# A change to a kernel

A Trainium2 kernel in raw Bass. Each change is traced through the code before it is run; then its result is given, and at the end why.

## The inputs

From the reference program:

~~~python
D_MODEL = 1024
BATCH = 1
SEQ = 512
DEPTH = 1
D_MIX = 2 * D_MODEL
D_CONV = D_MIX // 2
D_LRU = D_MIX - D_CONV
CONV_GROUPS = 8
LRU_HEADS = 8
LRU_HEAD_DIM = D_LRU // LRU_HEADS
CONV_KERNEL = 31
SHORT_CONV = 4
LRU_C = 8.0
D_IN = 3 * D_CONV + 2 * D_LRU
EPS = 1e-6
N_META = 16
GRID_W = 64
Q_BLOCK = 128
ROPE_THETA = 10000.0
MLA_HEADS = 4
Q_LORA = 256
KV_LORA = 128
NOPE_DIM = 128
ROPE_DIM = 64
V_DIM = 128
QK_DIM = NOPE_DIM + ROPE_DIM
GQA_HEADS = 4
GQA_KV_HEADS = 2
GQA_DIM = 128
AXIAL_HALF = GQA_DIM // 2
MLA_WIDTH = MLA_HEADS * V_DIM
GQA_WIDTH = GQA_HEADS * GQA_DIM
MIX_WIDTH = MLA_WIDTH + GQA_WIDTH
IN_SPLITS = (Q_LORA, KV_LORA, ROPE_DIM, GQA_HEADS * GQA_DIM, GQA_KV_HEADS * GQA_DIM, GQA_KV_HEADS * GQA_DIM)
IN_COLS = sum(IN_SPLITS)
IN_OFFSETS = tuple(int(o) for o in np.cumsum(IN_SPLITS)[:-1])
N_EXPERTS = 32
TOP_K = 4
D_FF = D_MODEL
SWIGLU_LIMIT = 7.0
SWIGLU_ALPHA = 1.702
RMS_EPS = 1e-6
LN_EPS = 1e-5
DEEPNORM_ALPHA = (2.0 * DEPTH) ** 0.25
def setup_inputs(seed=0):
    out = dict(first_inputs(seed))
    for name, value in second_inputs(seed + 1).items():
        if name != "x":
            out[name + "_2"] = value
    return out
def setup_inputs(seed=0):
    import zlib
    import numpy as np
    out = dict(_drawn_inputs(seed))
    spreads = {}
    factors = {'dw_b': 4.444,
     'cln_b': 6.888,
     'pw2_b': 3.803,
     'br': 8.0,
     'bi': 4.67,
     'g_q_a_2': 4.67,
     'g_q_gqa_2': 5.606,
     'g_k_gqa_2': 5.089,
     'b_router_2': 3.538,
     'b_gate_up_2': 8.0,
     'b_down_2': 6.41,
     'ln2_b_2': 2.853}
    for name, (base, spread) in spreads.items():
        noise = np.random.default_rng([zlib.crc32(name.encode()), seed]).standard_normal(out[name].shape)
        drawn = base * np.exp(spread * noise) if base else spread * noise
        out[name] = __import__('jax').numpy.asarray(drawn.astype(out[name].dtype))
    for name, factor in factors.items():
        out[name] = (out[name] * factor).astype(out[name].dtype)
    return out
~~~

## The kernel

This version passes the check below. Parts that the changes do not touch are left out, as marked.

~~~python
from contextlib import ExitStack
import math
import concourse.bass as bass
from concourse import mybir
F32 = mybir.dt.float32
F32R = mybir.dt.float32r
I32 = mybir.dt.int32
U32 = mybir.dt.uint32
ALU = mybir.AluOpType
ACT = mybir.ActivationFunctionType
AX = mybir.AxisListType
P = 128
D = 1024
# ... lines 14 to 24 left out
E = 32
TOPK = 4
HM = 4
NOPE, ROPE = 128, 64
# ... lines 29 to 32 left out
HALF_SLOTS = P // 2
BIG = 16
LOOPS = BIG - 2
BEFORE_LATE = E - 2
# ... lines 37 to 53 left out
ROWS = {"gate_b": 0, "final_g": 1024, "ln_emb_g": 2048, "ln_emb_b": 3072, "ln1_g": 4096, "ln1_b": 5120, "g_qk": 6144,
# ... lines 55 to 65 left out
T_IN = -1
T_GATE = T_IN + N_IN - 1
T_PW2 = T_GATE + N_GATE + 1
T_OUT = T_PW2 + N_PW2
T_IN2 = T_OUT + N_OUT
T_Q = T_IN2 + N_IN2
T_KV = T_Q + N_Q
T_O = T_KV + N_KV
N_PHASE1 = T_O + N_O
EXPERT_TILES = 12
SLOTS = 6
CHUNKS = 2 * EXPERT_TILES
SPLITS = 6
# ... lines 79 to 96 stand in the diff
ADDED = [sum(max(x - 1, 0) for x in FIRST_TAPS[:j]) for j in range(9)]
class Steps:
    def __init__(self, eng, sem):
        self.eng, self.sem, self.n = eng, sem, 0
    def go(self, ins):
        self.n += 1
        ins.then_inc(self.sem, 1)
    def wait(self):
        self.eng.wait_ge(self.sem, self.n)
    def link(self, ins):
        self.go(ins)
        self.wait()
def program(nc, a, out, h1_dram, y_dram):
    slot_rows = nc.dram_tensor("slot_rows", (E * T + P, 2), F32, kind="Internal").ap()
    list_dram = nc.dram_tensor("late_list", (2, LIST), I32, kind="Internal").ap()
    with ExitStack() as ctx:
        sems = {}
        def sig(name):
            if name not in sems:
                sems[name] = ctx.enter_context(nc.semaphore(name))
            return sems[name]
        def sb(name, shape, dt=F32):
            return ctx.enter_context(nc.sbuf_tensor(name, shape, dt))
        ps = ctx.enter_context(nc.psum_tensor("ps", [P, 8, 512], F32))
# ... lines 121 to 123 left out
        qk_rows = sb("qk_rows", [P, 2 * P + E])
        small = sb("small", [P, 512])
# ... lines 126 to 147 left out
        def cst(name, lo=0, hi=None, p=P):
            o, n = CONST[name]
            return const[0:p, o + lo:o + (n if hi is None else hi)]
        class Area:
            def __init__(self, at=0):
                self.at = at
            def take(self, *shape, of=None, base=R_FROM):
                n = math.prod(shape)
                assert self.at + n <= ARENA, (self.at, n)
                v = arena[:, self.at:self.at + n] if of is None else of[:, self.at - base:self.at - base + n]
                self.at += n
# ... lines 159 to 178 left out
        assert m1.at <= FILL_AT
# ... lines 180 to 211 left out
        assert m2.at <= KD * T
# ... lines 213 to 217 left out
        AT_H = m2.at
# ... lines 219 to 221 left out
        kgT_lo = [Area(m2.at - D + g * L).take(L, of=arena_r) for g in range(2)]
        m2.take(32)
        after_h = m2.at
        hz = [xTs, aTs, m2.take(2, KD, P, of=arena_r), m2.take(2, KD, P, of=arena_r), hTm]
        m2.take(P - 48)
        at_z = m2.at
# ... lines 228 to 257 left out
        ysb = m3.take(D)
# ... lines 259 to 263 left out
        assert m3.at <= AT_H - KD * E
# ... lines 265 to 282 left out
        both_halves = m3.take(HALF_SLOTS)
# ... lines 284 to 301 left out
        def col(name, n=None):
# ... lines 303 to 307 left out
            return small[:, o:o + n]
# ... lines 309 to 327 left out
        idx_g, idx_s, gate_s = slots[:, 0:1].bitcast(I32), slots[:, 2:3].bitcast(I32), slots[:, 3:4]
# ... lines 329 to 371 left out
        AT_A, AT_B, AT_C, AT_QP = 0, LC, LC + TC, 2 * LC + TC
# ... lines 373 to 383 left out
        def both_rows(tt, e):
            ident = cst("ident")
            return tt(eo[:], ident[:, bass.ds(e, 1)].to_broadcast([P, P]), ident[:, bass.ds(e + E, 1)].to_broadcast([P, P]),
                      ALU.add).then_inc(sig("eo_ready"), 1)
        def half_rows(e):
            own = cst("ident")[:, bass.ds(e, 2 * E)].rearrange("p (a b) -> p a b", b=E)[:, :, 0:1].to_broadcast([P, 2, HALF_SLOTS])
# ... lines 390 to 396 left out
        def by_chunk_of(x, small):
            return x if small else x.rearrange("p (k n) -> p k n", k=2)
# ... lines 399 to 453 left out
        def wait_alone(eng, sem, value):
            eng.wait_ge(sig("list_ready"), 1)
            eng.wait_ge(sem, value)
            eng.wait_ge(sig("list_ready"), 2)
        block = ctx.enter_context(nc.Block())
        @block.sync
        def _(sp):
# ... lines 461 to 497 left out
            for n in range(N_IN2):
                g, kk = n // 2, n % 2
                lo, w = ((0, 448), (448, 512), (960, 512))[g]
                load(T_IN2 + n, tile(T_IN2 + n)[:, 0:4 * w].rearrange("p (k n) -> p k n", k=4),
                     a["w_in_2"][kk * 512:(kk + 1) * 512, lo:lo + w].rearrange("(k p) n -> p k n", p=P))
# ... lines 503 to 508 left out
            def expert_tile(j, e):
                x = ring[:, j % SLOTS, :] if j % SLOTS < RING1 else ext[:, j % SLOTS - RING1, :]
                if j < 8:
                    half, g = j // 4, j % 4
                    src = a["w_gate_up_2"][bass.ds(e, 1), g * 256:(g + 1) * 256, half * D:(half + 1) * D]
                else:
                    src = a["w_down_2"][bass.ds(e, 1), (j - 8) * 256:(j - 7) * 256, :]
                rows = "o (k p) n -> p (o k) n" if j < 8 else "o (p k) n -> p (o k) n"
                sp.dma_start(x.rearrange("p (k n) -> p k n", k=2), src.rearrange(rows, p=P)).then_inc(tile_ready[j % SLOTS], 16)
# ... lines 518 to 525 left out
            def slot_free(it, before, j):
# ... lines 527 to 530 left out
                wait_alone(sp, sig("lo_ready"), sp.to_reg(it.pairs + (LEAD + j + 1)))
            def item_tiles(it, before):
                e = sp.value_load(eint[0:1, bass.ds(it.i, 1)], min_val=0, max_val=E - 1)
# ... lines 534 to 537 left out
            item_tiles(big_item(0), first_item())
            with sp.Fori(0, LOOPS) as k:
                item_tiles(small_item(k), big_item(k))
                item_tiles(big_item(k + 1), small_item(k))
            item_tiles(small_item(LOOPS), big_item(LOOPS))
# ... lines 543 to 546 left out
            wait_alone(sp, sig("lo_ready"), late_item(n_late).pairs)
            sp.wait_ge(sig("rows_added"), 1)
            for t in range(TC):
                sp.dma_start(ybuf[t], y_dram[t * P:(t + 1) * P, :]).then_inc(sig(f"side{t}_in"), 16)
# ... lines 551 to 558 left out
        def _(pool):
# ... lines 560 to 587 left out
            for j in range(KD):
                for q in range(1, FIRST_TAPS[j]):
                    at = ADDED[j] + q - 1
                    pool.wait_ge(sig("tap_made"), MADE[j] + q + 1)
                    if at > 0:
                        pool.wait_ge(sig("tap_added"), at)
                    G.tensor_tensor(vc[:, j, :], vc[:, j, :], tap_out[:, at % 4, :], ALU.add).then_inc(sig("tap_added"), 1)
            pool.wait_ge(sig("slots_stored"), 32)
            pool.wait_ge(sig("u_taken"), N_IN)
            pool.dma_start(gate1[:], a["rows"][:, ROWS["gate_b"]:ROWS["gate_b"] + D].partition_broadcast(P)).then_inc(sig("gateb_in"), 16)
            pool.dma_start(x2[:], a["x"].rearrange("(t p) d -> p t d", p=P)).then_inc(sig("xtok_in"), 16)
            pool.wait_ge(sig("pw2_ready"), 2 * N_PW2)
            pool.dma_start(rows1.rearrange("p a b -> p (a b)"),
                           a["rows"][:, ROWS["final_g"]:ROWS["final_g"] + 3 * D].partition_broadcast(P)).then_inc(sig("rows1_in"), 16)
            pool.dma_start(h[0:META, TC, :], a["meta_tokens_2"][:, :]).then_inc(sig("meta_in"), 16)
            def load_rows(dst, name, n, signal):
                pool.dma_start(dst, a["rows"][:, ROWS[name]:ROWS[name] + n].partition_broadcast(P)).then_inc(signal, 16)
# ... lines 605 to 611 stand in the diff
            load_rows(ln_rows[:, 1, :], "ln1_b", D, sig("ln_rows_in"))
            for q in range(2):
                pool.dma_start(bgu_raw[q * E:(q + 1) * E, :], a["b_gate_up_2"][:, :]).then_inc(sig("bgu_in"), 16)
            nc.gpsimd.memset(bgu_raw[2 * E:, :], 0.0).then_inc(sig("pads_zero"), 1)
            pool.wait_ge(sig("pads_zero"), 3)
            for q in range(3):
                pool.dma_start(bdown_raw[q * E:(q + 1) * E, :], a["b_down_2"][:, :]).then_inc(sig("bias_in"), 16)
            nc.gpsimd.memset(bdown_raw[3 * E:, :], 0.0).then_inc(sig("pads_zero"), 1)
            pool.wait_ge(sig("pads_zero"), 4)
            nc.gpsimd.memset(xe, 0.0).then_inc(sig("pads_zero"), 1)
            pool.wait_ge(sig("pads_zero"), 5)
            pool.wait_ge(sig("o_used"), 5)
            nc.gpsimd.memset(gm4[:, :, 3 * E:], 0.0).then_inc(sig("pads_zero"), 1)
# ... lines 625 to 627 left out
            for t in range(TC):
                pool.dma_start(y_dram[t * P:(t + 1) * P, :], h1[:, t, :]).then_inc(sig("y_begun"), 16)
            load_rows(ln_rows[:, 0, :], "ln2_g", D, sig("ln_rows_in"))
            load_rows(ln_rows[:, 1, :], "ln2_b", D, sig("ln_rows_in"))
            pool.wait_ge(sig("pads_zero"), 6)
            pool.wait_ge(sig("h1_stored"), 16 * TC)
            last_token = pool.to_reg(T - 1)
            last_slot = pool.to_reg(E * T - 1)
            def gather(rows):
                nc.gpsimd.indirect_dma_start(out=xe[0:rows.shape[0], :], out_offset=None, in_=h1_dram, in_offset=bass.IndirectOffsetOnAxis(rows, 0),
                                             bounds_check=last_token, oob_is_err=False).then_inc(sig("gathered"), 16)
            def store_pairs(lo, hi):
                for j in range(lo, hi):
                    nc.gpsimd.indirect_dma_start(out=slot_rows, out_offset=bass.IndirectOffsetOnAxis(row_at[:, j:j + 1], 0), in_=pair_rows[:, j, :],
                                                 in_offset=None, bounds_check=last_slot, oob_is_err=True).then_inc(sig("slots_stored"), 16)
            pool.wait_ge(sig("idx0_ready"), 1)
            gather(idx_first[:, 0:1])
# ... lines 645 to 650 left out
            pst.link(G.tensor_scalar(over, if4, float(T), None, ALU.mult))
            pst.link(G.tensor_tensor(place, place, over, ALU.add))
            pst.link(G.tensor_copy(row_at[:], place))
            pool.wait_ge(sig("slots_made"), 3)
            store_pairs(0, 2)
            pool.wait_ge(sig("idx0_ready"), 3)
            pool.dma_start(slot_s, slot_first[:]).then_inc(sig("slot_s_in"), 16)
            store_pairs(2, 8)
            pool.wait_ge(sig("idx0_ready"), 4)
            pool.wait_ge(sig("xt_ps"), 2)
            gather(idx_first[:, 1:2])
            pool.wait_ge(sig("list_ready"), 2)
# ... lines 663 to 670 stand in the diff
                for lo in range(0, dst.shape[0], n):
                    pool.dma_start(dst[lo:lo + n, :], slot_rows[bass.ds(b, n), :]).then_inc(signal, 16)
            def item_rows(it, before_small):
# ... lines 674 to 691 stand in the diff
                if it.next_small:
                    half_rows(e)
                else:
                    both_rows(nc.gpsimd.tensor_tensor, e)
            words = mkt.rearrange("p a e -> p (a e)")
            part = lambda at, n: words[:, at:at + n]
            more = part(0, 8 * E).rearrange("p (b e) -> p b e", b=8)
            lim, rest, upto, shifted, start, mine = (part(8 * E + q * E, E) for q in range(6))
            late_pair = part(0, 2 * E).rearrange("p (w e) -> p w e", w=2)
            at_part = cst("tok", 0, 1)
            def late_counts():
                pst.link(G.tensor_scalar(lim, large, float(HALF_SLOTS), float(HALF_SLOTS), ALU.mult, ALU.add))
                pst.link(G.tensor_tensor(rest, count, lim, ALU.subtract))
                for n in range(8):
                    pst.go(G.tensor_scalar(more[:, n, :], rest, float(n * HALF_SLOTS), None, ALU.is_gt))
# ... lines 707 to 711 left out
            def late_starts():
# ... lines 713 to 717 left out
                assert a_ is shifted
                pst.link(G.tensor_tensor(start, shifted, rest, ALU.subtract))
                pst.link(G.tensor_scalar(mine, start, at_part, None, ALU.is_le))
            def late_entries():
# ... lines 722 to 724 left out
                pst.link(G.tensor_scalar(start, start, -float(HALF_SLOTS), None, ALU.mult))
# ... lines 726 to 731 left out
            def late_rows():
                pst.link(G.tensor_scalar(upto[:, 0:1], at_part, float(HALF_SLOTS), None, ALU.mult))
                pst.link(G.tensor_tensor(late_pair[:, 1, 0:1], late_pair[:, 1, 0:1], upto[:, 0:1], ALU.add))
                pst.link(G.tensor_copy(late_i.bitcast(I32), late_pair[:, :, 0]))
                for w in range(2):
                    pool.dma_start(list_dram[w:w + 1, :].rearrange("o l -> l o"), late_i[0:LIST, w:w + 1].bitcast(I32)).then_inc(sig("late_in"), 16)
            def late_stored():
                pool.wait_ge(sig("late_in"), 32)
                for w, dst in enumerate((eint, bint)):
                    pool.dma_start(dst[0:1, E:E + LIST], list_dram[w:w + 1, :]).then_inc(sig("late_in"), 16)
            def late_loaded():
                pool.wait_ge(sig("late_in"), 64)
                G.tensor_scalar(nint[0:1, :], shifted[0:1, E - 1:E], 2.0, None, ALU.add).then_inc(sig("list_ready"), 1)
# ... lines 745 to 751 stand in the diff
                    item_rows(big_item(k + 1), True)
            two_items(0, 2)
            late_counts()
            two_items(2, 4)
            late_starts()
            two_items(4, 6)
            late_entries()
            two_items(6, 8)
            late_rows()
            two_items(8, 9)
            late_stored()
            two_items(9, 10)
            late_loaded()
            two_items(10, LOOPS)
            item_rows(small_item(LOOPS, True), False)
            pool.wait_ge(sig("list_ready"), 3)
            n_late = pool.value_load(nint[0:1, 0:1], min_val=2, max_val=LIST)
            n_items = n_late + BEFORE_LATE
            with pool.Fori(1, n_late) as j:
                item_rows(late_item(j), True)
# ... lines 772 to 779 left out
        def _(pe):
# ... lines 781 to 801 left out
            def attention(pe):
                mm = nc.tensor.matmul
                def scores(u):
# ... lines 805 to 817 left out
                    if hh < HM:
                        first, part = qpT[qt][-1] if hh >= qpT[qt][-1][0] else qpT[qt][0]
                        j = hh - first
                        for kr in (krT, krT_lo):
                            for dst, kk in keys:
                                i = mm(dst, part[:, j // 2, j % 2, :], kr[:, kk], start=False, stop=(kr is krT_lo))
# ... lines 824 to 873 left out
            def experts(pe):
                def running(lo, hi, lhs, cols, start, stop):
                    return mm(ps[:, 3 if lo < TC else 2, lo % TC * E:(lo % TC + hi - lo) * E], cst(lhs), cols, start=start, stop=stop)
# ... lines 877 to 903 left out
                def run(it):
# ... lines 905 to 910 left out
                    def pair(p, banks, lhs, k, start, stop, within, between):
                        step = 1 if p < 8 else 2
                        for n_ in range(2):
                            c = 2 * p + n_
                            pe.wait_ge(sig("hi_ready"), it.pairs * 2 + (c + 1))
                            m = product(c, banks, lhs, k + step * n_, 0, 0, start and n_ == 0, False)
                            if not it.small:
# ... lines 918 to 921 left out
                            if n_ == 0 and within is not None:
                                within()
                        if between is not None:
                            between()
                        pe.wait_ge(sig("lo_ready"), it.pairs + (LEAD + p + 1))
# ... lines 927 to 940 left out
                    def turn_sum(half):
                        pe.wait_ge(sig("comb"), it.at * 2 + (half + 1))
                        if half == 1:
                            pe.wait_ge(sig("act_ready"), i * 2 + 1)
                        for o in range(2):
                            for k in range(4):
                                at = (o * 4 + k) * HALF_SLOTS
                                m = mm(ps[:, 6, at:at + HALF_SLOTS], comb[:, k // 2 * 2 + o, k % 2 * P:(k % 2 + 1) * P], both_halves, start=True, stop=True)
# ... lines 949 to 957 left out
                    if it.small:
# ... lines 959 to 969 left out
                        pe.wait_ge(sig("y_ready"), i + 0)
# ... lines 971 to 978 left out
                    if it.rows is None:
# ... lines 980 to 982 left out
                    if it.rows is None:
# ... lines 984 to 987 left out
                    if it.rows is None:
# ... lines 989 to 995 left out
                    if it.rows is not None:
                        pe.wait_ge(sig("y_ready"), i + 0)
# ... lines 998 to 1006 left out
                run(first_item())
                with pe.Fori(0, LOOPS) as k:
                    run(big_item(k))
                    run(small_item(k))
                run(big_item(LOOPS))
                run(small_item(LOOPS, True))
                pe.wait_ge(sig("list_ready"), 3)
                n_late = pe.value_load(nint[0:1, 0:1], min_val=2, max_val=LIST)
                n_items = n_late + BEFORE_LATE
                with pe.Fori(1, n_late) as j:
                    run(late_item(j))
# ... lines 1018 to 1020 left out
                def rows_so_far(t, lo, hi):
                    pe.wait_ge(sig(f"side{t}_in"), 16 * (2 * N_MOD // 4 + 1))
                    for q in range(lo, hi):
# ... lines 1024 to 1030 left out
                wait_alone(pe, sig("y_ready"), n_items + 0)
# ... lines 1032 to 1036 left out
                wait_alone(pe, sig("y_ready"), n_items + 1)
# ... lines 1038 to 1347 left out
        def _(act):
# ... lines 1349 to 1354 left out
            A(lam_e, lam_abs, ACT.Exp, scale=-1.0).then_inc(sig("c_sig"), 1)
# ... lines 1356 to 1363 left out
            A(rep[:, 1, :], rep[:, 0, :], ACT.Exp, scale=-0.5).then_inc(sig("rstd"), 1)
            def lru_act(j):
# ... lines 1366 to 1375 left out
                st.go(A(s, r, ACT.Tanh, scale=rate[:, j:j + 1]))
                nc.scalar.preload_act_table_set("natural_log_exp_and_others")
                A(al, r, ACT.Exp, scale=nrate[:, j:j + 1]).then_inc(sig("a_ready"), 1)
# ... lines 1379 to 1383 left out
                A(r, r, ACT.Exp, scale=0.5, bias=cst("hln2")).then_inc(sig("mult"), 1)
# ... lines 1385 to 1394 left out
            def weights_high(s):
# ... lines 1396 to 1400 left out
                A(split_parts(s)[0][:, c_], tile(ring_tile(s))[:, c_], ACT.Copy).then_inc(sig("w_hi"), 1)
            def short_start(j):
                if j >= 2:
                    act.wait_ge(sig("xs"), j - 1)
                st.link(A(lxb[:, j % 2, STAPS - 1:], ps[:, 2 * (j % 2), :], ACT.Copy))
                if j >= 2:
                    act.wait_ge(sig("ylru"), j - 1)
                A(xs[:, j % 2, :], lxb[:, j % 2, 0:T], ACT.Identity, scale=ch("sc_w", j * STAPS), bias=ch("sc_b", j)).then_inc(sig("xs_begun"), 1)
            act.wait_ge(sig("pads_zero"), 2)
            for g in range(2):
                act.wait_ge(sig("vectors"), 4 + g)
                for k in range(4 * g, 4 * g + 4):
                    A(hT[:, k, :], hT[:, k, :], ACT.Identity, scale=gain[:, k:k + 1], bias=shift[:, k:k + 1]).then_inc(sig("hT"), 1)
                for k in range(4 * g, 4 * g + 4):
                    act.wait_ge(sig("hT"), k + 1)
                    A(hT_hi[k], hT[:, k, :], ACT.Copy).then_inc(sig("hT_hi"), 1)
                weights_high(-N_INR + g)
            for n in range(18):
# ... lines 1419 to 1423 left out
                if n < KD:
                    for q in range(FIRST_TAPS[n]):
                        src, w = v[:, n, q:q + T], ch("dw_w", n * TAPS + q)
                        if q == 0:
                            act.wait_ge(sig("u_taken"), n + 1)
                            A(vc[:, n, :], src, ACT.Identity, scale=w, bias=ch("dw_b", n)).then_inc(sig("tap_made"), 1)
                        else:
                            at = ADDED[n] + q - 1
                            if at >= 4:
                                act.wait_ge(sig("tap_added"), at - 3)
                            A(tap_out[:, at % 4, :], src, ACT.Copy, scale=w).then_inc(sig("tap_made"), 1)
# ... lines 1435 to 1438 left out
            for k in range(4, KD):
                act.wait_ge(sig("ylru"), KD)
                A(ylru_hi[k], ylru[:, k, :], ACT.Copy).then_inc(sig("parts_hi"), 1)
# ... lines 1442 to 1450 left out
            A(rep[:, 1, :], rep[:, 0, :], ACT.Exp, scale=-0.5).then_inc(sig("rstd"), 1)
# ... lines 1452 to 1454 left out
            for k in range(KD):
                act.wait_ge(sig("v_pass"), 2 * KD + k + 1)
                A(vc_hi[k], vc[:, k, :], ACT.Copy).then_inc(sig("v_act"), 1)
            gate_sig(N_IN - 1)
            weights_high(1)
            for n in range(N_PW2):
                for m in (2 * n, 2 * n + 1):
# ... lines 1462 to 1464 left out
                    A(scs_hi[m], scs[:, m, :], ACT.Copy).then_inc(sig("parts_hi"), 1)
                weights_high(n + 2)
            split_done(act, N_PW2 - 1)
            for k in range(4):
                A(ylru_hi[k], ylru[:, k, :], ACT.Copy).then_inc(sig("parts_hi"), 1)
# ... lines 1470 to 1476 left out
            def h_rstd(i):
# ... lines 1478 to 1481 left out
                A(emb_rstd[0:r, t:t + 1], emb_ln[0:r, t:t + 1], ACT.Exp, scale=-0.5).then_inc(sig("emb_rstd"), 1)
            def h_out(i):
                t = ORDER[i]
                for q in range(2):
                    act.wait_ge(sig("hT2_ps"), max(2 * i + q + 1, 2))
                    A(hz[t][:, 0, 4 * q:4 * q + 4, :], turned_h(i, q), ACT.Copy).then_inc(sig("hT2"), 1)
            def z_out(unit):
# ... lines 1489 to 1492 left out
                A(z[0:r, t, :], ps[0:r, Z_BANK[unit], 0:wd], ACT.Copy).then_inc(sig("z"), 1)
            def z_rstd(unit):
# ... lines 1495 to 1497 left out
                st.link(A(z_ln[:, c_], z_ss[:, c_], ACT.Ln, scale=1.0 / P, bias=cst("eps6")))
                A(z_ss[:, c_], z_ln[:, c_], ACT.Exp, scale=-0.5).then_inc(sig("z_rstd"), 1)
            def a_out(o):
# ... lines 1501 to 1504 left out
                if t < TC:
                    for k in range(2):
                        st.go(A(qanT[:, k, tk], ps[:, 0, k * P:(k + 1) * P], ACT.Copy, scale=ch("g_q_a", k)))
                st.link(A(kvanT[:, tk], ps[:, 0, 2 * P:2 * P + r], ACT.Copy, scale=ch("g_kv_a")))
                A(krT[:, tk], ps[:, 0, 3 * P:3 * P + r], ACT.Copy).then_inc(sig("turned"), 1)
            def b_out(t):
                act.wait_ge(sig("turned_ps"), AT_B + t + 1)
                A(qgT[:, :, t * P:(t + 1) * P], ps[:, 1, :].rearrange("p (h n) -> p h n", h=4), ACT.Copy).then_inc(sig("turned"), 1)
            def c_out(t):
                r = rows_of(t)
                act.wait_ge(sig("turned_ps"), AT_C + t + 1)
                A(kgT[:, :, t * P:t * P + r], ps[:, 2 + t % 2, 0:256].rearrange("p (h n) -> p h n", h=2)[:, :, 0:r], ACT.Copy).then_inc(sig("turned"), 1)
# ... lines 1517 to 1572 left out
            for j in range(HM):
                act.wait_ge(sig("qkn_ps"), j + 1)
                A(qnT[:, j, :], ps[:, BANK_QN[j], :], ACT.Copy).then_inc(sig("qkn"), 1)
            def values_out(t):
                r = rows_of(t)
                act.wait_ge(sig("vm_ps"), t + 1)
                A(vm[0:r, t, :], ps[0:r, BANK_QN[t] if t < TC else 2, :], ACT.Copy).then_inc(sig("vm"), 1)
            for t in range(LC):
                c_out(t)
                if t < HM:
                    act.wait_ge(sig("qkn_ps"), HM + t + 1)
                    A(knT[:, t, 0:T], ps[:, BANK_QN[t], :], ACT.Copy).then_inc(sig("qkn"), 1)
# ... lines 1585 to 1587 left out
            A(knT[:, :, T:L], ps[:, 3, 0:HM * META].rearrange("p (h n) -> p h n", h=HM), ACT.Copy).then_inc(sig("qkn"), 1)
            values_out(TC)
            for t in range(TC):
                act.wait_ge(sig("qpT_ps"), t + 1)
                for first, part in qpT[t]:
                    A(part, rope_ps(t, first, part), ACT.Copy).then_inc(sig("qkn"), 1)
            def probs(u):
                hh, qt = UNITS[u]
                scale = (NOPE + ROPE) ** -0.5 if hh < HM else P ** -0.5
# ... lines 1597 to 1599 left out
                A(pr[:, u % 2, :].rearrange("p (a b) -> p a b", a=2), ps[:, 2 * (u % 2):2 * (u % 2) + 2, 0:HALF], ACT.Exp,
                  bias=nmaxs[:, u:u + 1], scale=scale, accum_out=psums[:, u:u + 1]).then_inc(sig("prob"), 1)
            def turned(u):
# ... lines 1603 to 1605 left out
                A(pT[:, u % 2, 0:T], ps[:, 4, :], ACT.Copy).then_inc(sig("probT"), 1)
                A(pT[0:META, u % 2, T:LC * P], ps[0:META, 5, 0:P], ACT.Copy).then_inc(sig("probT"), 1)
            def mix_high(i):
# ... lines 1609 to 1615 left out
                A(dst[:, kk * 512:(kk + 1) * 512], tile(T_O + n)[:, kk * 512:(kk + 1) * 512], ACT.Copy,
                  scale=ch("g_o", 4 * (n // 2) + kk)).then_inc(sig("w_hi"), 1)
            def o_scale(t):
# ... lines 1619 to 1622 left out
                st.link(A(o_ln[:, c_], o_ss[:, c_], ACT.Ln, scale=1.0 / 512, bias=cst("eps6")))
                A(o_rstd[:, c_], o_ln[:, c_], ACT.Exp, scale=-0.5).then_inc(sig("o_rstd"), 1)
            def oT_high(t):
                act.wait_ge(sig("oT_ps"), t + 1)
                for q in range(2):
                    A(oT[t][:, 0, 4 * q:4 * q + 4, :], ps[:, TURN_BANK[t] + q, :].rearrange("p (k n) -> p k n", k=4), ACT.Copy).then_inc(sig("oT"), 1)
            def h1_rstd(t):
                act.wait_ge(sig("ln_var"), t + 1)
                st.link(A(ln_ln[:, t:t + 1], bn_mv[:, t, 1:2], ACT.Ln, bias=cst("eps5")))
                A(ln_rstd[:, t:t + 1], ln_ln[:, t:t + 1], ACT.Exp, scale=-0.5).then_inc(sig("ln_rstd"), 1)
            def h1_out(t):
                act.wait_ge(sig("h1T_ps"), t + 1)
                for q in range(2):
                    A(h1T[:, t % 2, 4 * q:4 * q + 4, :], ps[:, OUT_BANK[t] + q, :].rearrange("p (k n) -> p k n", k=4), ACT.Copy).then_inc(sig("h1T"), 1)
# ... lines 1637 to 1656 left out
            A(bgu[:], bgu_raw, ACT.Copy).then_inc(sig("bgu_hi"), 1)
            act.wait_ge(sig("bias_in"), 48)
            A(bdown, bdown_raw, ACT.Copy).then_inc(sig("bgu_hi"), 1)
# ... lines 1660 to 1676 left out
            A(gT, ps[:, 5, :], ACT.Copy).then_inc(sig("gT"), 1)
            def high(x, q, bank, signal, n):
                A(x[:, 0, 4 * q:4 * q + 4, 0:n], ps[:, bank, :].rearrange("p (k n) -> p k n", k=4)[:, :, 0:n], ACT.Copy).then_inc(signal, 1)
            def split_high_of(it, lo, hi):
                for c in range(lo, hi):
# ... lines 1682 to 1684 left out
                    act.wait_ge(sig("hi_used"), it.pairs * 2 + (c + 1))
                    if c % 2 == 0:
                        act.wait_ge(sig("lo_ready"), it.pairs + (c // 2 + 1))
                    A(split_part(0, c), chunk(c), ACT.Copy).then_inc(sig("hi_ready"), 1)
            split_high_of(first_item(), 0, 4)
            for q in range(2):
                act.wait_ge(sig("xt_ps"), q + 1)
                high(xTs, q, 7 - 6 * q, sig("xt_hi"), P)
            act.wait_ge(sig("h1_stored"), 16 * TC)
            act.wait_ge(sig("y_begun"), 16 * TC)
            def run(it):
                i = it.i
                def split_high(lo, hi):
                    split_high_of(it, lo, hi)
# ... lines 1699 to 1705 stand in the diff
                def relu(half):
                    n = 256 if it.small else 512
                    if it.small:
                        act.wait_ge(sig("at_ps"), i * 2 + (half + 1))
                        x_glu = ps[:, 6, 0:256]
                    else:
                        act.wait_ge(sig("lo_used"), it.pairs + (4 * (half + 1) + SPLITS // 2))
                        x_glu = by_chunk(half, 0)
                    A(by_chunk_of(glu[:, half, 0:n], it.small), x_glu, ACT.Relu, scale=-1.0, bias=top).then_inc(sig("glu_ready"), 1)
                def sigmoid_of(half):
                    n = 256 if it.small else 512
                    act.wait_ge(sig("glu_ready"), i * 2 + (half + 1))
                    A(gsig[:, half, 0:n], glu[:, half, 0:n], ACT.Sigmoid, scale=-SWALPHA, bias=sig_top).then_inc(sig("gsig_ready"), 1)
# ... lines 1719 to 1721 left out
                def act_high(half):
                    if it.small:
                        act.wait_ge(sig("act_ready"), i * 2 + (half + 1))
                        A(aTs[:, 0, 4 * half:4 * half + 4, 0:HALF_SLOTS], actv[:, half * 512:half * 512 + 256].rearrange("p (k n) -> p k n", k=4),
                          ACT.Copy).then_inc(sig("at_hi"), 1)
# ... lines 1727 to 1729 left out
                def next_high(q):
                    act.wait_ge(sig("xt_ps"), i * 2 + 3 + q)
                    high(xTs, q, 7 - 6 * q, sig("xt_hi"), HALF_SLOTS if it.next_small else P)
                if it.small:
# ... lines 1734 to 1751 left out
                if it.rows is None:
# ... lines 1753 to 1756 left out
                    split_high(5, 12)
                relu(0)
                split_high(12, 13)
                sigmoid_of(0)
                split_high(13, 18)
                act_high(0)
                split_high(18, 20)
                sigmoid(1)
                split_high(20, 22)
                act_high(1)
                next_high(0)
                split_high(22, 23)
# ... lines 1769 to 1778 stand in the diff
            with act.Fori(1, n_late) as j:
                run(late_item(j))
            act.wait_ge(sig("lo_used"), late_item(n_late).pairs + SPLITS // 2)
            act.wait_ge(sig("slot_s_in"), late_item(n_late).rows + 0)
            A(y_last[0], ps[:, 4:6, :].rearrange("p a b -> p (a b)"), ACT.Copy, scale=gate_s[:]).then_inc(sig("y_ready"), 1)
            nc.scalar.preload_act_table_set("natural_log_exp_and_others")
            def last_rstd(t):
                act.wait_ge(sig("ln_var"), TC + t + 1)
                st.link(A(ln_ln[:, t:t + 1], bn_mv[:, t, 1:2], ACT.Ln, bias=eps5y))
                A(ln_rstd[:, t:t + 1], ln_ln[:, t:t + 1], ACT.Exp, scale=-0.5).then_inc(sig("ln_rstd"), 1)
            for t in range(TC - 1):
                last_rstd(t)
                act.wait_ge(sig("ln2_vec"), t + 1)
                act.wait_ge(sig("ln_rstd"), TC + t + 1)
                A(ybuf[t], ybuf[t], ACT.Copy, scale=ln_rstd[:, t:t + 1]).then_inc(sig("ln2_normed"), 1)
            last_rstd(TC - 1)
        @block.vector
        def _(dve):
# ... lines 1797 to 1824 left out
            def scaled(lo, hi):
                for k in range(lo, hi):
# ... lines 1827 to 1833 left out
            def rest_of(lo, hi):
                for k in range(lo, hi):
# ... lines 1836 to 1891 left out
            def weights_low(s):
# ... lines 1893 to 1895 left out
                hi, lo = split_parts(s)
                V.tensor_tensor(lo[:, c_], tile(ring_tile(s))[:, c_], hi[:, c_], ALU.subtract).then_inc(sig("w_lo"), 1)
# ... lines 1898 to 1917 left out
            for n in range(N_IN):
# ... lines 1919 to 1927 left out
                elif n < 16:
# ... lines 1929 to 1934 left out
                    at = 0
                    for q in range(1, STAPS):
                        if q >= 2:
                            conv_taps(1)
                            dve.wait_ge(sig("dve_step"), at)
                        i = V.scalar_tensor_tensor(x_, lxb[:, j % 2, q:q + T], ch("sc_w", j * STAPS + q), x_, ALU.mult, ALU.add)
                        if q < STAPS - 1:
                            st.go(i)
                            at = st.n
# ... lines 1944 to 2074 left out
            def z_sums(unit):
                g, t = Z_UNITS[unit]
                r = rows_of(t)
                z, n_, at = ((zA, 3, 0), (zB, 4, 3), (zC, 2, 7))[g]
# ... lines 2079 to 2084 left out
                i = V.tensor_reduce(ss[0:r, t, at:at + n_], sq[0:r, 0:n_ * P].rearrange("p (g n) -> p g n", g=n_), AX.X, ALU.add)
# ... lines 2086 to 2092 left out
            def rotate(dst1, dst2, x1, x2_, cos, sin, t1, t2, signal=None):
# ... lines 2094 to 2099 left out
                if signal is None:
# ... lines 2101 to 2117 left out
            def rotate_heads(unit):
                g, t = Z_UNITS[unit]
                r = rows_of(t)
                z, n_, at, col0, first, two = ((zB, 4, 0, 0, AT_B, 2), (zC, 2, 4, P, AT_C, 4))[g - 1]
                dve.wait_ge(sig("z_rstd"), unit + 1)
                dve.wait_ge(sig("turned_ps"), first + max(t + 1 - two, 0))
                for q in range(n_):
                    st.go(V.scalar_tensor_tensor(z[0:r, t, q * P:(q + 1) * P], z[0:r, t, q * P:(q + 1) * P], ss[0:r, t, 3 + at + q:4 + at + q],
                                                 qk_rows[0:r, col0:col0 + P], ALU.mult, ALU.mult))
                st.wait()
                zz_ = z[0:r, t, 0:n_ * P].rearrange("p (h a b n) -> p h a b n", h=n_, a=2, b=2)
                rr = rot[0:r, t % two * n_ * P:(t % two + 1) * n_ * P].rearrange("p (h a b n) -> p h a b n", h=n_, a=2, b=2)
                t1 = rope[0:r, 0:n_ * 64].rearrange("p (h a n) -> p h a n", h=n_, a=2)
                t2 = rope2[0:r, 0:n_ * 64].rearrange("p (h a n) -> p h a n", h=n_, a=2)
                cc = tab[0:r, t, 64:128].rearrange("p (o a n) -> p o a n", o=1, a=2).to_broadcast([r, n_, 2, 32])
                sn = tab[0:r, t, 128:192].rearrange("p (o a n) -> p o a n", o=1, a=2).to_broadcast([r, n_, 2, 32])
                rotate(rr[:, :, :, 0, :], rr[:, :, :, 1, :], zz_[:, :, :, 0, :], zz_[:, :, :, 1, :], cc, sn, t1, t2, sig("rotated"))
            z_sums(0)
            z_sums(1)
            h_low(4)
            z_sums(2)
            weights_low(W_Z + 2)
            z_sums(3)
# ... lines 2141 to 2148 stand in the diff
                t = ORDER[o]
                tk = slice(t * P, t * P + rows_of(t))
                dve.wait_ge(sig("turned"), o + 1)
                lo_of(krT_lo[:, tk], ps[:, 0, 3 * P:3 * P + rows_of(t)], krT[:, tk])
            def qg_low(t):
                dve.wait_ge(sig("turned"), AT_B + t + 1)
                tk = slice(t * P, (t + 1) * P)
                lo_of(qgT_lo[:, :, tk], ps[:, 1, :].rearrange("p (h n) -> p h n", h=4), qgT[:, :, tk])
            def kg_low(t):
                r = rows_of(t)
                dve.wait_ge(sig("turned"), AT_C + t + 1)
                for g in range(2):
# ... lines 2161 to 2242 left out
            def nmax(u):
                hh, qt = UNITS[u]
                scale = (NOPE + ROPE) ** -0.5 if hh < HM else P ** -0.5
                dve.wait_ge(sig("scores_ps"), u + 1)
                st.link(V.tensor_reduce(nmaxs[:, u:u + 1], ps[:, 2 * (u % 2):2 * (u % 2) + 2, 0:HALF], AX.XY, ALU.max))
                V.tensor_scalar(nmaxs[:, u:u + 1], nmaxs[:, u:u + 1], -scale, None, ALU.mult).then_inc(sig("nmax"), 1)
# ... lines 2249 to 2254 left out
            def mix_low(i):
# ... lines 2256 to 2258 left out
                hi, lo = mix_parts(n)
                if kk == 0:
                    mix_free(dve, n)
                V.scalar_tensor_tensor(lo[:, c_], tile(T_O + n)[:, c_], ch("g_o", 4 * (n // 2) + kk), hi[:, c_], ALU.mult, ALU.subtract).then_inc(sig("w_lo"), 1)
# ... lines 2263 to 2315 left out
            def choose(t):
                k_ = slice(TOPK * t, TOPK * (t + 1))
                dve.wait_ge(sig("logits_ps"), t + 1)
                st.link(V.tensor_tensor(logit[:, t, :], ps[:, OUT_BANK[t], 0:E], qk_rows[:, 2 * P:2 * P + E], ALU.add))
# ... lines 2320 to 2326 left out
            def gates_of(lo, hi):
                n, k_ = hi - lo, slice(TOPK * lo, TOPK * hi)
                dve.wait_ge(sig("gate_exp"), hi)
                st.link(V.reciprocal(gsum[:, lo:hi], gsum[:, lo:hi]))
                st.link(V.scalar_tensor_tensor(gates[:, lo:hi, :], gates[:, lo:hi, :], 1.0 / ALPHA, spread(gsum[:, lo:hi], TOPK), ALU.mult, ALU.mult))
                st.link(V.tensor_tensor(mkt[:, k_, :], mk[:, k_, :], spread(gates[:, lo:hi, :].rearrange("p t k -> p (t k)"), E), ALU.mult))
                st.link(V.tensor_reduce(gmat[:, lo:hi, :], over_k(mkt[:, k_, :], n), AX.X, ALU.add))
                return V.tensor_copy(gm4[:, lo:hi, E:3 * E].rearrange("p t (o e) -> p t o e", o=2),
                                     gmat[:, lo:hi, :].rearrange("p t (o e) -> p t o e", o=1).to_broadcast([P, n, 2, E]))
# ... lines 2336 to 2338 left out
            def low(x, q, bank, signal, small):
                k_ = slice(4 * q, 4 * q + 4)
                turned = ps[:, bank, :].rearrange("p (k n) -> p k n", k=4)
                if small:
                    V.tensor_tensor(x[:, 0, k_, HALF_SLOTS:], turned[:, :, 0:HALF_SLOTS], x[:, 0, k_, 0:HALF_SLOTS], ALU.subtract).then_inc(signal, 1)
# ... lines 2344 to 2366 left out
            st.go(V.tensor_tensor(both_halves, cst("ident", 0, HALF_SLOTS), cst("ident", HALF_SLOTS, P), ALU.add))
# ... lines 2368 to 2393 left out
            def split_low_of(it, p):
                dve.wait_ge(sig("hi_ready"), it.pairs * 2 + (2 * p + 2))
                dve.wait_ge(sig("lo_used"), it.pairs + (p + 1))
# ... lines 2397 to 2427 left out
            def run(it):
# ... lines 2429 to 2431 left out
                def activation(half):
                    if it.small:
# ... lines 2434 to 2436 left out
                    a_, g_ = (by_chunk_of(x, it.small) for x in (actv[:, half * 512:half * 512 + n], gsig[:, half, 0:n]))
                    dve.wait_ge(sig("glu_ready"), i * 2 + (half + 1))
                    V.tensor_scalar(a_, x_lin, LIMIT, -LIMIT, ALU.min, ALU.max)
                    dve.wait_ge(sig("gsig_ready"), i * 2 + (half + 1))
                    V.scalar_tensor_tensor(g_, x_glu, LIMIT, g_, ALU.min, ALU.mult).then_inc(sig("lin_ready"), 1)
                    dve.wait_ge(sig("lin_ready"), i * 2 + (half + 3))
                    V.scalar_tensor_tensor(a_, a_, 1.0, g_, ALU.add, ALU.mult).then_inc(sig("act_ready"), 1)
                def act_low(half):
                    dve.wait_ge(sig("at_hi"), i * 2 + (half + 1))
                    if it.small:
                        k_ = slice(4 * half, 4 * half + 4)
                        V.tensor_tensor(aTs[:, 0, k_, HALF_SLOTS:], actv[:, half * 512:half * 512 + 256].rearrange("p (k n) -> p k n", k=4),
# ... lines 2449 to 2459 stand in the diff
                    split_low(7)
                    split_low(8)
                    act_low(0)
                    split_low(9)
                    activation(1)
                    split_low(10)
                    act_low(1)
                    next_low(0)
                    split_low(11)
                    next_low(1)
                    return
                activation(0)
                split_low(6)
                split_low(7)
                act_low(0)
                split_low(8)
                activation(1)
                split_low(9)
                act_low(1)
                split_low(10)
                split_low(11)
# ... lines 2481 to 2490 stand in the diff
            n_items = n_late + BEFORE_LATE
            with dve.Fori(1, n_late) as j:
                run(late_item(j))
            dve.wait_ge(sig("ln_rows_in"), 64)
            wait_alone(dve, sig("slot_s_in"), late_item(n_late).rows)
            st.link(V.tensor_copy(last_rows, idx_s))
            for t in range(TC):
                i = V.tensor_scalar(oh_last[:, t, :], cst("iota"), float(t * P), last_rows, ALU.add, ALU.is_equal)
            i.then_inc(sig("oh_ready"), 1)
            wait_alone(dve, sig("y_ready"), n_items + 0)
            V.scalar_tensor_tensor(y_last[1], ps[:, 4:6, :].rearrange("p a b -> p (a b)"), gate_s[:], y_last[0], ALU.mult, ALU.subtract).then_inc(sig("y_ready"), 1)
            def last_stats(t):
# ... lines 2503 to 2556 left out
def kernel(**inputs):
# ... lines 2558 to 2574 left out
    arrays["rows"] = np.concatenate([x["mod_b"][0][2 * D:], x["final_g"], x["ln_emb_g_2"], x["ln_emb_b_2"], x["ln1_g_2"][0], x["ln1_b_2"][0],
# ... lines 2576 to 2578 left out
    pairs = np.stack([np.concatenate([cv, lx, cs[0::2]]), np.concatenate([cg, ls, cs[1::2]])], 1)
    arrays["w_in"] = w[:, :, pairs, :].transpose(2, 1, 0, 3, 4).reshape(N_IN, P, TILE)
# ... lines 2581 to 2589 left out
    y_dram = nc.dram_tensor("y_rows", (TOPK * T, D), F32, kind="Internal").ap()
    out = nc.dram_tensor("out_0", (T, D), F32, kind="ExternalOutput").ap()
    program(nc, a, out, h1_dram, y_dram)
    r = run_bass_kernel_spmd(nc, [feeds], core_ids=[0])
    return r.results[0]["out_0"].reshape(1, T, D)
~~~

## The check

Each version is built for the chip and then run in the instruction-level simulator with its race detector on. The run must end, and the outputs must be finite and agree with the reference within bounds. A version can fail by a data race, a semaphore race, a deadlock, NaN or inf, wrong values, a read of memory that it has not written, or a refusal by the build. The simulator fills memory that was never written with NaN and refuses most reads of bytes that still belong to an earlier tile.

## Change 1, to the kernel above

~~~diff
--- before.py
+++ after.py
@@ -79,18 +79,18 @@
 PAIRS = CHUNKS // 2
 LEAD = SPLITS // 2
 class Item:
-    def __init__(self, i, small, next_small, pairs, at, rows):
+    def __init__(self, i, small, next_small, pairs, at, rows, joined=None):
         self.i, self.small, self.next_small = i, small, next_small
-        self.pairs, self.at, self.rows = pairs, at, rows
+        self.pairs, self.at, self.rows, self.joined = pairs, at, rows, joined
 def first_item():
     return Item(0, False, False, 0, None, None)
-def big_item(k):
-    return Item(k * 2 + 1, False, True, k * 2 * PAIRS + PAIRS, None, k * 48 + 16)
+def big_item(k, after_small=True):
+    return Item(k * 2 + 1, False, True, k * 2 * PAIRS + PAIRS, None, k * 48 + 16, k if after_small else None)
 def small_item(k, last=False):
     return Item(k * 2 + 2, True, last, k * 2 * PAIRS + 2 * PAIRS, k, k * 48 + 32)
 def late_item(j, back=0):
     return Item(j + (BEFORE_LATE - back), True, True, j * PAIRS + (BEFORE_LATE - back) * PAIRS,
-                j + (BEFORE_LATE - back - BIG), j * 32 + ((BEFORE_LATE - back) * 32 - BIG * 16))
+                j + (BEFORE_LATE - back - BIG), j * 32 + ((BEFORE_LATE - back) * 32 - BIG * 16), j + (BEFORE_LATE - back - BIG))
 FIRST_TAPS = (8, 7, 7, 9, 9, 9, 8, 6)
 MERGED = (0, 1)
 MADE = [sum(FIRST_TAPS[:j]) for j in range(9)]
@@ -605,7 +605,7 @@
             pool.wait_ge(sig("h_ready"), LC)
             pool.dma_start(tab[:, 0:TC, :], a["tab"][0:T, :].rearrange("(t p) n -> p t n", p=P)).then_inc(sig("tab_in"), 16)
             pool.dma_start(tab[0:META, TC, :], a["tab"][T:L, :]).then_inc(sig("tab_in"), 16)
-            load_rows(qk_rows[:], "g_qk", 2 * P + E, sig("rows2_in"))
+            load_rows(qk_rows[:], "g_qk", 2 * P + E, sig("tab_in"))
             pool.wait_ge(sig("o_taken"), 8 * TC)
             pool.dma_start(wrouter, a["w_router_2"].rearrange("(k p) e -> p k e", p=P)).then_inc(sig("router_in"), 16)
             load_rows(ln_rows[:, 0, :], "ln1_g", D, sig("ln_rows_in"))
@@ -663,8 +663,8 @@
             pool.wait_ge(sig("hi_used"), SPLITS + 11)
             both_rows(nc.gpsimd.tensor_tensor, pool.value_load(eint[0:1, 1:2], min_val=0, max_val=E - 1))
             store_pairs(8, TC * TOPK)
-            def scatter(lo, hi):
-                nc.gpsimd.indirect_dma_start(out=y_dram, out_offset=bass.IndirectOffsetOnAxis(idx_s[0:hi - lo, :], 0), in_=ysb[lo:hi, :], in_offset=None,
+            def scatter(n):
+                nc.gpsimd.indirect_dma_start(out=y_dram, out_offset=bass.IndirectOffsetOnAxis(idx_s[0:n, :], 0), in_=ysb[0:n, :], in_offset=None,
                                              bounds_check=last_token, oob_is_err=False, compute_op=ALU.add).then_inc(sig("scattered"), 16)
             def load_slots(dst, item, n, signal):
                 b = pool.value_load(bint[0:1, bass.ds(item, 1)], min_val=0, max_val=E * T - HALF_SLOTS)
@@ -674,18 +674,18 @@
                 m = it.i
                 wait_alone(pool, sig("xt_ps"), pool.to_reg(m * 2 + 2))
                 wait_alone(pool, sig("slot_g_in"), pool.to_reg(m * 16))
+                gather(idx_g[0:HALF_SLOTS, :] if it.next_small else idx_g)
                 wait_alone(pool, sig("y_ready"), pool.to_reg(m + 0))
-                scatter(0, HALF_SLOTS if before_small else P)
-                gather(idx_g[0:HALF_SLOTS, :] if it.next_small else idx_g)
                 if before_small:
-                    wait_alone(pool, sig("scattered"), pool.to_reg(it.rows - 16))
-                    scatter(HALF_SLOTS, P)
+                    scatter(HALF_SLOTS)
+                else:
+                    scatter(P)
                 wait_alone(pool, sig("gathered"), pool.to_reg(m * 16 + 32))
                 if it.small:
                     load_slots(slot_g[0:HALF_SLOTS, :], m + 2, HALF_SLOTS, sig("slot_g_in"))
                 else:
                     load_slots(slot_g, m + 2, P, sig("slot_g_in"))
-                wait_alone(pool, sig("scattered"), pool.to_reg(it.rows + 0))
+                wait_alone(pool, sig("scattered"), pool.to_reg(m * 16))
                 load_slots(slot_s, m, HALF_SLOTS if it.small else P, sig("slot_s_in"))
                 wait_alone(pool, sig("hi_used"), pool.to_reg(it.pairs * 2 + (SPLITS + (15 if it.small else 11))))
                 e = pool.value_load(eint[0:1, bass.ds(m + 1, 1)], min_val=0, max_val=E - 1)
@@ -745,7 +745,7 @@
             pool.wait_ge(sig("slots_stored"), 16 * (TC * TOPK + 2))
             pool.wait_ge(sig("y_begun"), 16 * TC)
             load_slots(slot_g[0:HALF_SLOTS, :], 2, HALF_SLOTS, sig("slot_g_in"))
-            item_rows(big_item(0), False)
+            item_rows(big_item(0, False), False)
             def two_items(lo, hi):
                 with pool.Fori(lo, hi) as k:
                     item_rows(small_item(k), False)
@@ -1699,7 +1699,11 @@
                 def output():
                     act.wait_ge(sig("lo_used"), it.pairs + SPLITS // 2)
                     act.wait_ge(sig("slot_s_in"), it.rows + 0)
-                    A(ysb, ps[:, 4:6, :].rearrange("p a b -> p (a b)"), ACT.Copy, scale=gate_s[:]).then_inc(sig("y_ready"), 1)
+                    if it.joined is not None:
+                        A(ysb[0:HALF_SLOTS, :], ps[0:HALF_SLOTS, 4:6, :].rearrange("p a b -> p (a b)"), ACT.Copy,
+                          scale=gate_s[0:HALF_SLOTS, :]).then_inc(sig("y_half"), 1)
+                    else:
+                        A(ysb, ps[:, 4:6, :].rearrange("p a b -> p (a b)"), ACT.Copy, scale=gate_s[:]).then_inc(sig("y_ready"), 1)
                 def rows_out(half):
                     act.wait_ge(sig("lo_used"), it.pairs + (4 * (half + 1) + SPLITS // 2))
                     A(comb, ps[:, 2 * half:2 * half + 2, :].rearrange("p b (n w) -> p w (b n)", w=4), ACT.Copy).then_inc(sig("comb"), 1)
@@ -1769,10 +1773,10 @@
                 next_high(1)
                 split_high(23, 24)
             run(first_item())
+            run(big_item(0, False))
             with act.Fori(0, LOOPS) as k:
-                run(big_item(k))
                 run(small_item(k))
-            run(big_item(LOOPS))
+                run(big_item(k + 1))
             run(small_item(LOOPS, True))
             act.wait_ge(sig("list_ready"), 3)
             n_late = act.value_load(nint[0:1, 0:1], min_val=2, max_val=LIST)
@@ -2141,8 +2145,7 @@
             weights_low(W_Z + 3)
             z_sums(4)
             weights_low(W_Z + 4)
-            dve.wait_ge(sig("tab_in"), 32)
-            dve.wait_ge(sig("rows2_in"), 16)
+            dve.wait_ge(sig("tab_in"), 48)
             def lo_of(low_, ps_, high_):
                 V.tensor_tensor(low_, ps_, high_, ALU.subtract).then_inc(sig("qk_lo"), 1)
             def kr_low(o):
@@ -2449,11 +2452,17 @@
                                         aTs[:, 0, k_, 0:HALF_SLOTS], ALU.subtract).then_inc(sig("at_lo"), 1)
                     else:
                         low(aTs, half, 6, sig("at_lo"), False)
+                def join_halves():
+                    dve.wait_ge(sig("y_half"), it.joined + 1)
+                    V.scalar_tensor_tensor(ysb[0:HALF_SLOTS, :], ps[HALF_SLOTS:, 4:6, :].rearrange("p a b -> p (a b)"), gate_s[0:HALF_SLOTS, :],
+                                           ysb[0:HALF_SLOTS, :], ALU.mult, ALU.add).then_inc(sig("y_ready"), 1)
                 def next_low(q):
                     dve.wait_ge(sig("xt_hi"), i * 2 + 3 + q)
                     low(xTs, q, 7 - 6 * q, sig("xt_lo"), it.next_small)
                 for p in range(4 if it.rows is None else 0, 6):
                     split_low(p)
+                    if p == 2 and it.joined is not None:
+                        join_halves()
                 if it.small:
                     split_low(6)
                     activation(0)
@@ -2481,10 +2490,10 @@
                 next_low(0)
                 next_low(1)
             run(first_item())
+            run(big_item(0, False))
             with dve.Fori(0, LOOPS) as k:
-                run(big_item(k))
                 run(small_item(k))
-            run(big_item(LOOPS))
+                run(big_item(k + 1))
             run(small_item(LOOPS, True))
             dve.wait_ge(sig("list_ready"), 3)
             n_late = dve.value_load(nint[0:1, 0:1], min_val=2, max_val=LIST)
~~~

### Trace

1. The hunks in order.
 - Item: new field `joined`. It is `k` for `big_item(k)` unless `after_small=False`, and `j + (BEFORE_LATE - back - BIG)` for `late_item`.
 - Pool, rows load: the `qk_rows` load now increments `tab_in` instead of `rows2_in`.
 - Pool `scatter`: takes `n` and uses rows 0:n of `ysb` and `idx_s`.
 - Pool `item_rows`: the gather moves ahead of the `y_ready` wait. There is one scatter per item, and the `scattered` wait becomes `m * 16`.
 - Pool: `item_rows(big_item(0, False), False)`.
 - ACT `output`: a joined item copies only PSUM partitions 0-63 of banks 4 and 5 to `ysb[0:64]` and increments a new semaphore, `y_half`.
 - ACT and DVE loops: rotated to first, big 0, then (small k, big k+1).
 - DVE: `tab_in` 48 replaces `tab_in` 32 plus `rows2_in` 16.
 - DVE `join_halves`: called after `split_low(2)`. It waits for `y_half`, adds PSUM partitions 64-127 and increments `y_ready`.

2. `tab_in`. Three printed DMAs add 16 each, so 48 is the full total and the DVE wait means all three have landed, as the Trainium skill's DMA page requires (only the full increment means landed data). Other readers of `tab` or `qk_rows` in the left-out lines cannot be checked. The printed uses in `rotate_heads` and `choose` are on the DVE. The call sites that run `rotate_heads` are left out, and `choose` belongs to the later router stage.

3. Moved gather. Does it overwrite `xe` while PE still reads it? Before it stand `wait_alone(pool, sig("xt_ps"), ... m * 2 + 2)` and the `slot_g_in` wait, unchanged. The wait it now precedes, `y_ready`, concerns `ysb`, which the gather does not touch. The gather reads `h1_dram` and the scatter writes `y_dram`, so they do not meet. `slot_g` is reloaded after `gathered >= m*16 + 32`, as before. Closed.

4. Count of `scattered`. Each `item_rows` call now issues exactly one scatter of 16. For m = 1 the count is 16, for m = 2 it is 32, for m = 3 it is 48. The wait `m * 16` matches each time. The slot reload is therefore ordered after the scatter reads `idx_s` and `ysb`. The tail of the pool block after the late loop is left out, so any wait there on `scattered` cannot be judged.

5. Count of `slot_s_in`. The initial load gives 16. Big item 0 (m = 1) loads `slot_s` with n = 128 as one DMA, giving 32. Small item 0 (m = 2) loads 128 rows with n = 64 as two DMAs, giving 64. `big_item(1).rows` = 48 + 16 = 64, which agrees. `rows` stays right for this semaphore.

6. Overwriting `ysb`. ACT's next output waits for `slot_s_in >= it.rows`; that load is issued after the `scattered` wait, so the prior scatter has read `ysb`. Closed.

7. Count of `y_ready`. Item i emits the output of item i-1 and raises the count by one. Unjoined items do it in ACT: i = 1 gives 1, and i = 2 (small 0, after big 0, `joined` None) gives 2. Joined items do it in DVE: i = 3 should give 3. PE's `y_ready >= i + 0` and the pool's `m + 0` fit that, provided the DVE instruction runs.

8. Operands of `join_halves`. in0 is PSUM partitions 64-127. in1 `ysb[0:64]` and scalar `gate_s[0:64]` are both SBUF starting at 0, and the output starts at 0. Only one tensor input is from PSUM, and the two SBUF inputs start in one quadrant. ACT's read of banks 4 and 5 finishes before `y_half`, and PE writes there only after `y_ready`. The PE result is also complete: ACT waited for `lo_used >= it.pairs + SPLITS // 2` before incrementing `y_half`. No fault found here.

9. Count of `y_half`. Do the wait values match the increments? The only printed increment is ACT's `.then_inc(sig("y_half"), 1)` under `if it.joined is not None`.
 - `first_item()`: `joined` None, 0.
 - `big_item(0, False)`: None, 0.
 - `small_item(0)`: default None, 0.
 - k = 0, `big_item(1)`: `joined` = 1. ACT increments, so the value is 1.
 DVE in the same item runs `dve.wait_ge(sig("y_half"), it.joined + 1)`, which is `>= 2`. The value is 1.

10. Is the offset the same later, or does one site compensate? In a middle trip, k = 7, `big_item(8)` has `joined` 8. Items `big_item(1..8)` have made 8 increments, and the wait asks 9. In the last trip, k = 13, `big_item(14)` makes the 14th and the wait asks 15. `late_item(1)` has `joined` = 1 + 30 - 16 = 15; its ACT increment is the 15th and the wait asks 16. So `joined` already is the inclusive count at every site, and the wait is one too high throughout. A start value of 1 would cure it, but no printed line increments this newly introduced semaphore earlier.

11. Can ACT run ahead and supply the second increment from `big_item(2)` while DVE waits? DVE stands in `big_item(1)` after `split_low(2)`, with p = 3 and onwards not issued. The engines use `lo_ready` with an offset of `LEAD` = 3: PE waits for `it.pairs + (LEAD + p + 1)`, and the p loop in DVE's `run` starts at p = 4 for the first item. Even counting the lead, `split_low(0..2)` brings `lo_ready` to at most about `it.pairs + 6`. ACT's `split_high_of` at an even c waits for `it.pairs + (c // 2 + 1)`. At c = 12 that is `it.pairs + 7`. `split_high(12, 13)` belongs to this same `big_item(1)`, so ACT stops there. Independently of the exact lead, ACT's `act_high(0)` in this item needs DVE's `activation(0)`, which comes after the p loop. ACT therefore cannot reach `small_item(1)`, let alone `big_item(2)`.

12. The others. PE needs `y_ready >= 3` and further `lo_ready`, both from DVE. Pool's `item_rows` for m = 3 waits for `y_ready` 3. SP waits on `lo_ready` for free slots. Nothing outside the cycle increments `y_half`. This closes the cycle: DVE waits for `y_half` = 2, whose producer ACT waits for DVE.

13. Rotated loops. ACT and DVE issue first, big 0, (small k, big k+1) for k = 0..13, then small 14. PE issues (big k, small k) for k = 0..13, then big 14, small 14. Both give the same sequence of items, so the rotation is sound and only avoids a conditional inside the loop.

14. Weighing. The step 9 mismatch is met at item 3 on every schedule. The items before it follow balanced counts, and no race was found before that point. The left-out tail of the pool block matters only later. The forecast is a hang at the first joined item: `y_half` stands at 1 while DVE asks for 2.

Verdict before the run: it deadlocks (chance of passing: 4 in 100).

### Result

The version deadlocked.

~~~text
DeadlockException: Deadlock detected!
simulate(): machine quiescent with 15 timeline(s) still parked — deadlock:
  Core 0: ACT waits for PE, PE waits for DVE, DVE waits for ACT.
  The program has branches, so an instruction said to be still to come may never run.
  Core 0: ACT is stuck at I-9563 (Activation, kernel.py:1718): lo_used (Sem208) is 42 and must be >= 43. PE I-6611 (Matmult, kernel.py:909) adds 1 on each pass of its loop, and PE is stuck in that loop at I-6676; 59 more instructions would add to it.
  Core 0: PE is stuck at I-6676 (Matmult, kernel.py:909): lo_ready (Sem120) is 42 and must be >= 43. DVE I-12163 (TensorTensor, kernel.py:2400) adds 1 on each pass of its loop, and DVE is stuck in that loop at I-12307; 47 more instructions would add to it.
  Core 0: DVE is stuck at I-12307 (TensorScalarPtr, kernel
~~~

## Trying a fix

Steps 9 to 11 found this fault. DVE is parked, likely at the `y_half` wait (its line is cut), after `lo_ready` 42; PE needs 43 there, and ACT needs `lo_used` 43. The repair must ask for `joined` itself, the inclusive count.

~~~diff
--- before.py
+++ after.py
@@ -2454,5 +2454,5 @@
                         low(aTs, half, 6, sig("at_lo"), False)
                 def join_halves():
-                    dve.wait_ge(sig("y_half"), it.joined + 1)
+                    dve.wait_ge(sig("y_half"), it.joined + 0)
                     V.scalar_tensor_tensor(ysb[0:HALF_SLOTS, :], ps[HALF_SLOTS:, 4:6, :].rearrange("p a b -> p (a b)"), gate_s[0:HALF_SLOTS, :],
                                            ysb[0:HALF_SLOTS, :], ALU.mult, ALU.add).then_inc(sig("y_ready"), 1)
~~~

The wait becomes 1 at `big_item(1)`, 14 at `big_item(14)` and 15 at `late_item(1)`, each equal to the increments made. ACT cannot add the next one before DVE passes the wait, so no semaphore race should appear. The remaining risk is a fault the hang hid: the left-out place of `output()` in a small item, the unprinted Pool tail, or values of the joined halves. The counts printed for `y_ready`, `scattered` and `slot_s_in` agree, so a pass is likely. Chance of passing: 88 in 100.

The patched version passed the check.

The run confirms that the hang is gone and that the items and the tail complete with accepted values. Only the value of the `y_half` wait differs, which bears out that wait as the place where DVE was parked, although its message is cut; the patched version was not run on a chip. The patch cures the fault and gives up nothing of the change. "The repair must ask for `joined` itself" is too narrow: `joined` stored one lower in `big_item` and `late_item` would match `+ 1`. No run tested the moved gather or the `tab_in` hunk alone.

## Why change 1 failed

The rule comes from the code: a wait must not ask for more than the increments that can happen before it passes. Before the change there was no `y_half`: in the printed code of the items ACT alone wrote `ysb` and raised `y_ready` for it. On a chip the same wait is unsatisfiable, and the Trainium skill's hang page names unsatisfiable semaphore waits as a cause of hangs; not run.

The trace in hindsight. The trace's forecast was right. Step 9 decided it, and step 10 carried the offset correctly through k = 7, k = 13 and `late_item(1)`. Step 11 is false where it says of `split_high(12, 13)` that "ACT stops there": `relu(0)` comes first, and the message has ACT waiting for `lo_used`. Its bound for `lo_ready`, 36 + 6 = 42, is exact. Step 8's claim about when PE writes banks 4 and 5, and step 11's reliance on `act_high(0)` in a big item, rest partly on left-out lines. The patched version settles the doubts left in steps 2 and 4 for the simulator only.

To carry over. When a change adds a semaphore that only some items increment, count the increments that can come before the wait in the first such item passes and compare them with its value. Here the index starts at 1 in that item, so it already is the inclusive count.
